# A change to a kernel

A Trainium2 kernel in raw Bass. Each change is traced through the code before it is run; then its result is given, and at the end why.

## The inputs

From the reference program:

~~~python
D_MODEL = 2048
BATCH = 1
SEQ = 512
DEPTH = 1
CHUNK = 64
D_MIX = D_MODEL
SB_HEADS = 8
SB_HEAD_DIM = 128
D_SB = SB_HEADS * SB_HEAD_DIM
POOL_WINDOWS = (2, 4, 8, 16)
POOL_GROUPS = len(POOL_WINDOWS)
D_POOL = D_MIX - D_SB
POOL_GROUP = D_POOL // POOL_GROUPS
D_IN = 4 * D_SB + 2 * D_POOL
Q_BLOCK = 128
EPS = 1e-6
kernel_name = "hybrid_stickbreak_pool_block"
_drawn_inputs = setup_inputs
def setup_inputs(seed: int = 0) -> dict:
    key = jax.random.key(seed)
    ks = jax.random.split(key, 8)
    x = jax.random.normal(ks[0], (BATCH, SEQ, D_MODEL), jnp.float32)
    pre_norm_gain = 1.0 + 0.05 * jax.random.normal(ks[1], (DEPTH, D_MODEL), jnp.float32)
    w_in = jax.random.normal(ks[2], (DEPTH, D_MODEL, D_IN), jnp.float32) * D_MODEL ** -0.5
    w_pool = jax.random.normal(ks[3], (DEPTH, POOL_GROUPS, POOL_GROUP, POOL_GROUP), jnp.float32) * POOL_GROUP ** -0.5
    pool_scale = 1.0 + 0.1 * jax.random.normal(ks[4], (DEPTH, D_POOL), jnp.float32)
    w_out = jax.random.normal(ks[5], (DEPTH, D_MIX, D_MODEL), jnp.float32) * D_MIX ** -0.5
    post_norm_gain = 1.0 + 0.05 * jax.random.normal(ks[6], (DEPTH, D_MODEL), jnp.float32)
    return {"x": x, "pre_norm_gain": pre_norm_gain, "w_in": w_in, "w_pool": w_pool,
            "pool_scale": pool_scale, "w_out": w_out, "post_norm_gain": post_norm_gain}
def setup_inputs(seed=0):
    import zlib
    import numpy as np
    out = dict(_drawn_inputs(seed))
    spreads = {}
    factors = {}
    for name, (base, spread) in spreads.items():
        noise = np.random.default_rng([zlib.crc32(name.encode()), seed]).standard_normal(out[name].shape)
        drawn = base * np.exp(spread * noise) if base else spread * noise
        out[name] = __import__('jax').numpy.asarray(drawn.astype(out[name].dtype))
    for name, factor in factors.items():
        out[name] = (out[name] * factor).astype(out[name].dtype)
    return out
~~~

## The kernel

This version passes the check below. Parts that the changes do not touch are left out, as marked.

~~~python
from contextlib import ExitStack
import concourse.bass as bass
from concourse import mybir
F32 = mybir.dt.float32
F32R = mybir.dt.float32r
ACT = mybir.ActivationFunctionType
ALU = mybir.AluOpType
AX_X = mybir.AxisListType.X
P = 128
BANK = 512
SEQ = 512
D = 2048
# ... lines 13 to 17 left out
WINDOWS = (2, 4, 8, 16)
MAX_WINDOW = WINDOWS[-1]
TT = SEQ // P
# ... lines 21 to 35 left out
KH = KT // 2
OPERAND = KH * SEQ
QUARTER = KH * P
# ... lines 39 to 45 left out
RAW_SLOTS = 7
HI_SLOTS = 3
# ... lines 48 to 57 left out
PAIRS = KH // 2
PARTS = {"A": PAIRS // 2, "B": PAIRS}
LATE = [("A", 0, 0), ("A", 0, 1)]
LATE += [("A", p, q) for q in range(PARTS["A"]) for p in (1, 2, 6)]
LATE += [("A", p, q) for p in (4, 5, 3) for q in range(PARTS["A"])]
LATE += [("B", p, q) for q in range(PAIRS) for p in (0, 1, 2, 6)]
LATE += [("B", p, q) for p, q in ((4, 0), (4, 1), (3, 0), (4, 2), (4, 3), (3, 1), (3, 2), (3, 3))]
LATE += [("B", 5, q) for q in range(PAIRS)]
# ... lines 66 to 69 left out
SPLIT_ORDER = list(range(LAST - PAIRS)) + [t for q in range(PAIRS) for t in (LAST - PAIRS + q, LAST + q)]
# ... lines 71 to 76 left out
BLOCKS = len(COLUMNS)
A0, A1, B0, B1 = range(1, BLOCKS)
def late_end(g, p):
    return LATE_OF[g, p, PARTS[g] - 1]
def step_of(u, p):
    return V_STEPS + PRODUCTS * u + p
def half_slot(j):
    return ROLE[LAST_UNIT][j % RAW_SLOTS]
def late_slot(t):
    r = t % LATE_SLOTS
    return half_slot(r + 1) if r < RAW_SLOTS else r
def slot_turns():
# ... lines 89 to 93 left out
    for i in range(1, V_STEPS):
        lands(("v", i), i % RAW_SLOTS)
# ... lines 96 to 104 left out
def hybrid_layer(nc, xT, x, pre_gain, w_v, w_heads, w_pool, pool_scale, w_out, post_gain, out):
    with ExitStack() as ctx:
        def sb(name, shape, dt=F32, scope=ctx):
            return scope.enter_context(nc.sbuf_tensor(name, shape, dt))
        def sem(name):
            return ctx.enter_context(nc.semaphore(name))
        with ExitStack() as early:
            fill = sb("fill", [P, P], scope=early)
        with ExitStack() as early:
            sb("x_rows_pad", [P, 5 * OPERAND], scope=early)
            x_rows = sb("x_rows", [P, TT * D], scope=early)
        a_ops = sb("a_ops", [P, PRODUCTS * OPERAND], F32R)
        mix = sb("mix", [P, KT * SEQ])
        with ExitStack() as heads:
            raw = sb("raw", [P, RAW_SLOTS * QUARTER], scope=heads)
# ... lines 120 to 128 stand in the diff
        rstd_col = sb("rstd_col", [P, TT])
        ss_col = sb("ss_col", [P, TT])
        ms_col = sb("ms_col", [P, TT])
        neg_half = sb("neg_half", [P, 1])
        ones_col = sb("ones_col", [P, 1])
        pre_gain_col = sb("pre_gain_col", [P, KT])
        pool_scale_col = sb("pool_scale_col", [P, 2 * GROUPS])
        count_fix = sb("count_fix", [P, GROUPS * MAX_WINDOW])
        positions = sb("positions", [P, MAX_WINDOW])
        out_ss = sb("out_ss", [P, TT * BLOCKS])
# ... lines 139 to 142 left out
        with ExitStack() as values:
            x_hi = [sb(f"x_hi{i}", [P, SEQ], F32R, values) for i in range(X_SLOTS)]
            x_lo = [sb("x_lo0", [P, SEQ], F32R, values)]
            sum1 = sb("sum1", [P, SEQ], scope=values)
            sum2 = sb("sum2", [P, SEQ], scope=values)
            x_lo += [sb(f"x_lo{i}", [P, SEQ], F32R, values) for i in range(1, X_SLOTS)]
            rstd_rows = sb("rstd_rows", [P, SEQ], scope=values)
        with ExitStack() as outs:
            o_hi3 = sb("o_hi3", [P, CHUNK], F32R, outs)
            o_lo3 = sb("o_lo3", [P, CHUNK], F32R, outs)
        with ExitStack() as outs:
            post_gain_rows = sb("post_gain_rows", [P, D], scope=outs)
            with ExitStack() as more:
                raw_more = sb("raw_more", [P, 2 * QUARTER], scope=more)
            raw_more_lo = sb("raw_more_lo", [P, 2 * QUARTER], F32R, outs)
        with ExitStack() as heads:
            tri_lo = sb("tri_lo", [P, TRI_COLS], F32R, heads)
            tri_hi = sb("tri_hi", [P, TRI_COLS], F32R, heads)
        with ExitStack() as heads:
            tri = sb("tri", [P, TRI_COLS], scope=heads)
        with ExitStack() as heads:
# ... lines 164 to 169 left out
        with ExitStack() as heads:
            sb("q_pad", [P, SEQ], scope=heads)
            q_raw = sb("q_raw", [P, SEQ], scope=heads)
            sb("k_pad", [P, SEQ], scope=heads)
            k_raw = sb("k_raw", [P, SEQ], scope=heads)
            wp_raw = sb("wp_raw", [P, 2 * P], scope=heads)
        sb("tri_kept", [P, 2 * TRI_COLS])
        v_hi = sb("v_hi", [P, SEQ], F32R)
        v_lo = sb("v_lo", [P, SEQ], F32R)
        with ExitStack() as heads:
            cumsum = sb("cumsum", [P, MAX_WINDOW + SEQ], scope=heads)
            work = sb("work", [P, SEQ], scope=heads)
        sb("cumsum_pad", [P, MAX_WINDOW])
        mixed_hi = sb("mixed_hi", [P, SEQ], F32R)
        with ExitStack() as heads:
# ... lines 185 to 190 stand in the diff
        gate_work = sb("gate_work", [P, SEQ])
        with ExitStack() as heads:
            later_lo = sb("later_lo", [P, HALF], F32R, heads)
            later_hi = sb("later_hi", [P, HALF], F32R, heads)
        with ExitStack() as heads:
            later_sum = sb("later_sum", [P, HALF], scope=heads)
        later = {1: (later_sum[:, :], later_hi[:, :], later_lo[:, :]),
                 0: (first_sum[:, :], mixed_hi[:, 0:WIDTH[1]], mixed_lo[:, 0:WIDTH[1]])}
        p1_neg = sb("p1_neg", [P, SEQ])
        ps = ctx.enter_context(nc.psum_tensor("ps", [P, 8 * BANK], F32))
# ... lines 201 to 206 left out
        V_BANK = ((ACC, ACC + 1, 2, 0), (1, Y, POOL, POOL + 1))
        def product_bank(g):
            return bank(ACC + g % 2)
        def rows_bank(s):
            return bank(ACC + s)
        A_BANK = {0: 0, 2: 0, 5: 0, 1: 1, 3: 1, 6: 2, 4: 3}
        def a_bank(p):
            return bank(A_BANK[p])
        def a_tile(p, i):
# ... lines 216 to 221 stand in the diff
        gain_loaded = sem("gain_loaded")
        scale_loaded = sem("scale_loaded")
        rows_gain_loaded = sem("rows_gain_loaded")
        x_loaded = [sem(f"x_loaded{i}") for i in range(V_STEPS)]
        w0_loaded = [sem(f"w0_loaded{i}") for i in range(2)]
        raw_loaded = [sem(f"raw_loaded{i}") for i in range(LATE_SLOTS)]
        x_rows_loaded = [sem(f"x_rows_loaded{i}") for i in range(TT)]
        wp_loaded = sem("wp_loaded")
        out_stored = sem("out_stored")
# ... lines 231 to 307 left out
        s_summed = sem("s_summed")
        s_hi_done = sem("s_hi_done")
        s_split = sem("s_split")
# ... lines 311 to 314 left out
        late_done = sem("late_done")
# ... lines 316 to 318 left out
        a_kept = sem("a_kept")
        a_joined = sem("a_joined")
# ... lines 321 to 343 left out
        def a_rows(i, dc):
            at = (KH + 4 * i) * SEQ
            a, b = COLUMNS[dc]
            return by_token_tile(mix[:, at:at + 4 * SEQ])[:, :, a:b]
# ... lines 348 to 350 left out
        ROW_TILES += [(2, A0), (3, A0), (2, A1), (3, A1), (0, A0), (1, A0), (0, A1), (1, A1)]
# ... lines 352 to 356 left out
        def late_raw(t, lo=False):
            slot = late_slot(t)
            if slot < RAW_SLOTS:
                return raw_slot(raw_lo if lo else raw, slot)
            if slot < RAW_SLOTS + 2:
                return raw_slot(raw_more_lo if lo else raw_more, slot - RAW_SLOTS)
            return (raw_last_lo if lo else raw_last)[:, :]
        def late_weights_of(g, col, half, q):
            if g == "A":
                chunk = w_out[KK + half * PARTS["A"] + q].rearrange("p (k c) -> p k c", k=KC)
                return chunk[:, :, col * HALF:(col + 1) * HALF]
            q += half * PAIRS
            a = q % 2 * QUARTER
            return w_out[KK * (2 + col) + q // 2][:, a:a + QUARTER]
        def late_place(t):
            raw_t = late_raw(t)
            return raw_t.rearrange("p (k c) -> p k c", k=KC) if LATE[t][0] == "A" else raw_t
# ... lines 374 to 378 left out
        SUMS = {("A", q): 2 * q + 1 for q in range(PARTS["A"])}
        SUMS.update({("B", q): 2 * (PARTS["A"] + q) + 1 for q in range(PAIRS)})
# ... lines 381 to 397 left out
        def raw_slot(t, slot):
            return t[:, slot * QUARTER:(slot + 1) * QUARTER]
        def hi_slot(g):
            return w_hi[:, g % HI_SLOTS * QUARTER:(g % HI_SLOTS + 1) * QUARTER]
        def late_hi(t):
            if t < LAST:
                return hi_slot(t)
            a = OP_AT[1] * OPERAND + (t - LAST) * QUARTER
            return a_ops[:, a:a + QUARTER]
        def step_slot(g):
            if g < V_STEPS:
                return g % RAW_SLOTS
# ... lines 410 to 438 left out
        def p2_copy(u):
            return cumsum[:, MAX_WINDOW:] if u % UNIT_KINDS == 0 else unit_tiles(u)[1]
        block = ctx.enter_context(nc.Block())
        @block.sync
        def _(sp):
# ... lines 444 to 452 left out
            def load_v(i):
                if i >= RAW_SLOTS:
                    sp.wait_ge(step_done, i - RAW_SLOTS + 1)
                slot = i % RAW_SLOTS
# ... lines 457 to 480 left out
            def load_b(u, p):
                n1, n2 = unit_chunks(u)
                n = n1 if p in (0, 1, 5) else n2
                a = QUARTER if p in (3, 5) else 0
                slot = ROLE[u][p]
                sp.dma_start(raw_slot(raw, slot),
                             w_heads[n][:, a:a + QUARTER]).then_inc(raw_loaded[slot], 16)
# ... lines 488 to 503 left out
            def load_half(j):
                slot = half_slot(j)
                a = j % 2 * QUARTER
                sp.dma_start(raw_slot(raw, slot),
                             w_out[OUT_KK[j // 2]][:, a:a + QUARTER]).then_inc(raw_loaded[slot], 16)
            def load_late(t):
                if t < LATE_STEPS:
                    dst, src = late_place(t), late_base(t)
                else:
                    n = t - LATE_STEPS
                    a = n % 2 * QUARTER
                    dst, src = late_raw(t), x[ROW_ORDER[n // 2]][:, a:a + QUARTER]
                sp.dma_start(dst, src).then_inc(raw_loaded[late_slot(t)], 16)
            for j in range(RAW_SLOTS):
                sp.wait_ge(step_done, step_of(LAST_UNIT, j) + 1)
                load_half(j)
            sp.wait_ge(o_split, 1)
            load_half(RAW_SLOTS)
            for t in range(RAW_SLOTS - 1):
                sp.wait_ge(o_split, t + 2)
                load_late(t)
# ... lines 525 to 534 stand in the diff
                sp.wait_ge(late_done, t - LATE_SLOTS + 1)
                load_late(t)
                if t == LATE_STEPS - 1:
                    sp.wait_ge(late_done, late_end("B", 2) + 1)
                    for s in TAIL_ROWS:
                        sp.dma_start(tail_rows(s, 0, D), x[s]).then_inc(tail_loaded[s], 16)
            stored = 0
            for s in ROW_ORDER:
                for a, b in FINAL:
                    stored += 1
# ... lines 545 to 548 left out
        def _(act):
            act.dma_start(pre_gain_col[:, :], pre_gain).then_inc(gain_loaded, 16)
            act.preload_act_table_set("natural_log_exp_and_others")
            def x_hi_of(i):
# ... lines 553 to 556 left out
                act.activation(x_hi[i % X_SLOTS][:, :], mix_tile(k), ACT.Copy,
                               scale=pre_gain_col[:, k:k + 1]).then_inc(x_hi_done, 1)
            def w_hi_of(g):
# ... lines 560 to 563 left out
                elif p in (0, 3, 5):
                    act.wait_ge(raw_loaded[slot], TURN[u, p])
                elif p == 1:
                    act.wait_ge(t1_summed, 16 * (u + 1))
                elif p == 4:
# ... lines 569 to 571 left out
                if g >= HI_SLOTS:
                    act.wait_ge(step_done, g - HI_SLOTS + 1)
                act.activation(hi_slot(g), raw_slot(raw, slot), ACT.Copy).then_inc(w_hi_done, 1)
# ... lines 575 to 588 left out
            def a_hi_of(q, op):
                dst = operand(0, op, q)
                if op in (A11, A12, A22):
                    act.wait_ge(hn_done, 4 * (q + 1))
                    half, tok = {A11: (0, 0), A12: (1, 0), A22: (1, 1)}[op]
                    act.activation(dst, pairs(mix, q, half, tok), ACT.Copy).then_inc(a_hi_done, 1)
                    return
                act.wait_ge(a_summed, 4 * q + (R1, S2, S3, S4).index(op) + 1)
                if op == S3:
                    act.activation(dst, pairs(mix, q, 0, 1), ACT.Copy).then_inc(a_hi_done, 1)
                else:
                    act.activation(dst, split3((sum2 if op == S2 else sum1)[:, :]),
                                   ACT.Copy).then_inc(a_hi_done, 1)
            def v_drain(g, s):
# ... lines 603 to 609 left out
                act.activation(dst, bank(V_BANK[g][s]).rearrange("p (h d) -> p h d", h=KC), ACT.Copy,
# ... lines 611 to 614 left out
            act.activation(w_hi[:, 0:BANK], raw[:, 0:BANK], ACT.Copy).then_inc(w0_hi_done, 1)
            act.wait_ge(w0_loaded[1], 16)
            act.activation(w_hi[:, BANK:2 * BANK], raw[:, BANK:2 * BANK], ACT.Copy).then_inc(w_hi_done, 1)
# ... lines 618 to 628 left out
            for i in range(2, V_STEPS):
                if i == 2:
                    act.wait_ge(rstd_turned, 1)
                    for to in (2, 3):
                        for q in range(QUADRANTS):
                            act.activation(rstd_part(to, q), turned_part(q), ACT.Copy).then_inc(rstd_spread, 1)
# ... lines 635 to 653 left out
            def copy_out(u, p):
# ... lines 655 to 657 left out
                if p == 0:
                    if r in (2, 4):
                        act.wait_ge(v_ready, h + 1)
                    act.activation(p0_copy(u), src, ACT.Copy).then_inc(copied, 1)
                elif p == 1:
                    if u > 0:
                        act.wait_ge(folded, 3 * u)
                    act.activation(p1_neg[:, :], src, ACT.Copy, scale=-1.0).then_inc(copied, 1)
                elif p == 2:
                    if r in (2, 4):
                        act.wait_ge(u_mixed, h + 1)
                    act.activation(p2_copy(u), src, ACT.Copy, scale=-1.0).then_inc(copied, 1)
                else:
                    act.wait_ge(folded, 3 * u + 3)
                    act.activation(unit_tiles(u)[0][:, HALF:SEQ], src[:, HALF:SEQ],
                                   ACT.Copy).then_inc(copied, 1)
            def k_hi_of(h, u):
                act.wait_ge(folded, 3 * u + 2)
                act.activation(k_hi[:, :], k_raw[:, :], ACT.Copy).then_inc(qk_hi_done, 1)
            def q_hi_of(h, u):
                act.wait_ge(combined, 4 * u + 4)
                act.activation(q_hi[:, :], q_raw[:, :], ACT.Copy, scale=SCALE).then_inc(qk_hi_done, 1)
# ... lines 680 to 687 left out
            def softplus_hi_of(h):
# ... lines 689 to 691 left out
                act.activation(tri_hi[:, :], tri[:, :], ACT.Copy).then_inc(softplus_hi, 1)
            def later_copy_of(h, u):
# ... lines 694 to 698 left out
                act.activation(later[0][0][:, 0:P], tri[:, START[1]:START[1] + P],
                               ACT.Copy).then_inc(later_copied, 1)
                act.wait_ge(folded, 3 * u + 2)
                act.activation(later[1][0][:, 0:P], tri[:, START[2]:START[2] + P],
                               ACT.Copy).then_inc(later_copied, 1)
            def later_hi_of(h):
# ... lines 705 to 707 left out
                for n, b in enumerate((1, 0)):
                    act.wait_ge(later_summed, 2 * h + n + 1)
                    act.activation(later[b][1], later[b][0], ACT.Copy).then_inc(later_hi_done, 1)
# ... lines 711 to 713 left out
            def weights_hi_of(h):
                act.wait_ge(weights_masked, 2 * h + 2)
                act.activation(tri_hi[:, :], tri[:, :], ACT.Copy).then_inc(weights_hi, 1)
            def v_hi_of(h):
# ... lines 718 to 721 left out
                act.activation(v_hi[:, :], mix_tile(h), ACT.Copy).then_inc(v_hi_done, 1)
# ... lines 723 to 741 left out
            def mixed_hi_of(z):
                act.wait_ge(u_mixed, z + 1)
                act.activation(mixed_hi[:, :], work[:, :], ACT.Copy).then_inc(mixed_hi_done, 1)
            def wp_hi_of(z):
                act.wait_ge(wp_loaded, 16 * (z + 1))
                act.activation(wp_hi[:, :], wp_raw[:, :], ACT.Copy).then_inc(wp_hi_done, 1)
            def mix_hi_of(k):
# ... lines 749 to 753 left out
                act.activation(mix_part(k, 0), mix_tile(k), ACT.Copy).then_inc(mix_hi_done, 1)
            def o_hi_of(n):
                if n < OUT_SLOTS - 1:
                    act.wait_ge(step_done, step_of(LAST_UNIT, 4 + n) + 1)
                elif n == OUT_SLOTS - 1:
# ... lines 759 to 761 left out
                for b in range(2):
                    j = 2 * n + b
                    act.wait_ge(raw_loaded[half_slot(j)], TURN["half", j])
                    act.activation(out_weights(0, n % OUT_SLOTS)[:, b * QUARTER:(b + 1) * QUARTER],
                                   raw_slot(raw, half_slot(j)), ACT.Copy).then_inc(o_hi_done, 1)
# ... lines 767 to 873 left out
            def s_hi_of(q, op):
                act.wait_ge(o_chunk_done, op)
                if op == 3:
                    act.wait_ge(s_summed, 3 * PAIRS + 2 * q + 2)
                    src = sum_pair(o_sum[q % 2])
                else:
                    act.wait_ge(s_summed, 3 * q + op)
                    src = sum_pair(o_sum[op - 1])
                act.activation(s_operand(0, op, q), src, ACT.Copy).then_inc(s_hi_done, 1)
            def s3_hi_of(q):
                act.wait_ge(o_chunk_done, KK)
                act.wait_ge(s_summed, 3 * q + 3)
                act.activation(s3_operand(0, q), mix_pair(q, 0, 1), ACT.Copy).then_inc(s3_hi_done, 1)
            def late_hi_of(t):
                g, p, q = LATE[t]
                if p == 1:
                    act.wait_ge(late_t1[g, q], 16)
                elif p == 4:
                    act.wait_ge(late_t3[g, q], 16)
                elif p in (2, 6):
                    act.wait_ge(late_summed, SUMS[g, q] + (2, 6).index(p))
                else:
# ... lines 896 to 903 stand in the diff
                    act.wait_ge(late_done, late_end("B", 1) + 1)
                act.activation(late_hi(t), late_raw(t), ACT.Copy).then_inc(late_hi_done, 1)
            def rows_square(s, dc):
                n = rows_count(s, dc)
                if dc == 0:
                    act.wait_ge(*((rows_done, s + 1) if s < TT - 1 else (o_chunk_done, KK)))
                    src = rows_bank(s)
                elif (s, dc) in A_FIRST and dc == A1:
                    act.wait_ge(late_done, late_end("A", 3) + 1)
                    src = a_tile(3, s)
                elif dc in (A0, A1):
                    act.wait_ge(a_joined, 5 if (s, dc) in A_FIRST else 3 if dc == A0 else 4)
                    src = rows_tile_of(s, dc)
                elif s < 2 and dc == B0:
                    act.wait_ge(c11_done, s + 1)
                    src = form_bank(5, s)
                elif s < 2:
                    act.wait_ge(late_done, late_end("B", 3) + 1)
                    src = form_bank(3, s)
                else:
                    act.wait_ge(joined, 6 + B_SECOND.index((s, dc)) + 1)
                    src = rows_tile_of(s, dc)
                if n > 1:
                    act.wait_ge(rows_squared, n - 1)
                at = ss_at(s, dc)
                junk = work[:, 0:COLUMNS[dc][1] - COLUMNS[dc][0]]
                if (s, dc) == (LAST_ROW, B0):
                    act.wait_ge(root_set, 1)
                    act.activation(cumsum[:, 0:BANK + 1], last_tile, ACT.Square, scale=float(D) ** -0.5,
                                   accum_out=out_ms[:, s:s + 1]).then_inc(rows_squared, 1)
                elif (s, dc) in ((0, A1), (0, B1)):
                    act.activation(junk, src, ACT.Square, scale=not_first[:, 0:1],
                                   accum_out=out_ss[:, at:at + 1]).then_inc(rows_squared, 1)
                else:
# ... lines 938 to 948 stand in the diff
                                   scale=-1.0).then_inc(a_kept, 1)
            def keep_of(p, i):
                if p == 0:
                    act.wait_ge(late_done, late_end("B", 0) + 1)
                else:
                    act.wait_ge(joined, 2 + i + 1)
                act.wait_ge(s3_split, PAIRS)
                if p == 0:
                    act.activation(rows_tile_of(i, B1), form_bank(0, i), ACT.Copy).then_inc(kept, 1)
                else:
                    act.activation(rows_tile_of(2 + i, B1), form_bank(1, i), ACT.Copy,
                                   scale=-1.0).then_inc(kept, 1)
# ... lines 961 to 981 stand in the diff
                    a_keep_of(1)
                if t == late_end("A", 4) + 1:
                    for tile in A_SECOND:
                        rows_square(*tile)
                if t == late_end("A", 3) + 1:
                    for tile in A_FIRST:
                        rows_square(*tile)
                if t == late_end("B", 0) + 1:
                    keep_of(0, 0)
                    keep_of(0, 1)
                if t == late_end("B", 6) + 1:
                    keep_of(1, 0)
                    keep_of(1, 1)
                if t == late_end("B", 4) + 1:
                    for tile in B_SECOND:
                        rows_square(*tile)
            for tile in ROW_TILES[-4:]:
                rows_square(*tile)
        @block.vector
        def _(dve):
# ... lines 1002 to 1021 left out
            def w_sum(u, p):
# ... lines 1023 to 1032 left out
                dve.tensor_tensor(raw_slot(raw, ROLE[u][p]), raw_slot(raw, ROLE[u][a]),
                                  raw_slot(raw, ROLE[u][b]), ALU.add).then_inc(w_summed, 1)
# ... lines 1035 to 1085 left out
            for i in (1, 2, 3):
                x_lo_of(i)
                w_lo_of(i)
                if i == 2:
# ... lines 1090 to 1092 left out
                    for g, w in enumerate(WINDOWS):
                        dve.tensor_scalar(count_fix[:, g * MAX_WINDOW:(g + 1) * MAX_WINDOW],
# ... lines 1095 to 1099 left out
            dve.tensor_scalar(ms_col[:, :], ss_col[:, :], 1.0 / D, EPS, ALU.mult,
                              ALU.add).then_inc(ms_ready, 1)
# ... lines 1102 to 1136 left out
            def fold_c22(u):
# ... lines 1138 to 1140 left out
                dve.tensor_tensor(n2[:, HALF:SEQ], p1_neg[:, 0:HALF], p1_neg[:, HALF:SEQ],
                                  ALU.add).then_inc(folded, 1)
            def combine(u, p):
# ... lines 1144 to 1147 left out
                if p == 3:
# ... lines 1149 to 1155 left out
                    dve.tensor_tensor(n2[:, 0:HALF], n2[:, 0:HALF], n2[:, HALF:SEQ],
                                      ALU.add).then_inc(folded, 1)
                elif p == 4:
# ... lines 1159 to 1161 left out
                elif p == 5:
                    kept = p0_copy(u)
                    dve.tensor_tensor(kept, kept, src, ALU.add).then_inc(combined, 1)
# ... lines 1165 to 1167 left out
                    dve.tensor_tensor(n1[:, 0:HALF], kept[:, 0:HALF], kept[:, HALF:SEQ],
                                      ALU.add).then_inc(folded, 1)
                else:
                    dve.wait_ge(copied, 4 * u + 4)
                    dve.tensor_tensor(n1[:, HALF:SEQ], src[:, 0:HALF], n1[:, HALF:SEQ],
                                      ALU.add).then_inc(combined, 1)
# ... lines 1174 to 1181 left out
            def softplus_of(h):
                dve.wait_ge(z_ln, h + 1)
                dve.scalar_tensor_tensor(tri[:, :], scores, 0.0, tri[:, :],
                                         ALU.max, ALU.add).then_inc(softplus_done, 1)
            def later_sum_of(h, u):
# ... lines 1187 to 1191 left out
                dve.tensor_tensor(second[:, P:], tri[:, START[2] + P:START[2] + WIDTH[2]],
                                  tri[:, START[3]:START[3] + P], ALU.add).then_inc(later_summed, 1)
# ... lines 1194 to 1197 left out
                dve.tensor_tensor(first[:, P:], tri[:, START[1] + P:START[1] + WIDTH[1]], second,
                                  ALU.add).then_inc(later_summed, 1)
# ... lines 1200 to 1230 left out
            def u_window_of(z):
# ... lines 1232 to 1241 left out
                dve.tensor_tensor_scan(cumsum[:, MAX_WINDOW:], ones_col[:, 0:1].to_broadcast([P, SEQ]),
                                       src, 0.0, ALU.mult, ALU.add).then_inc(u_summed, 1)
                lagged = MAX_WINDOW - WINDOWS[z // 2]
                dve.wait_ge(u_summed, z + 1)
                dve.tensor_tensor(work[:, :], cumsum[:, MAX_WINDOW:], cumsum[:, lagged:lagged + SEQ],
                                  ALU.subtract).then_inc(u_window, 1)
            def u_mixed_of(z):
                i = z // 2
                dve.wait_ge(u_window, z + 1)
                dve.tensor_tensor(work[:, 0:MAX_WINDOW], work[:, 0:MAX_WINDOW],
                                  count_fix[:, i * MAX_WINDOW:(i + 1) * MAX_WINDOW],
# ... lines 1253 to 1276 left out
            def o_lo_of(n):
                for b in range(2):
                    j = 2 * n + b
                    cols = slice(b * QUARTER, (b + 1) * QUARTER)
# ... lines 1281 to 1285 left out
            for u in range(UNITS):
# ... lines 1287 to 1289 left out
                for p in range(PRODUCTS):
# ... lines 1291 to 1303 left out
                    if u == 0 and p == 1:
                        dve.memset(cumsum[:, 0:MAX_WINDOW], 0.0).then_inc(vec_const, 1)
# ... lines 1306 to 1399 left out
            def s_sums(q):
# ... lines 1401 to 1405 left out
                else:
                    dve.wait_ge(s_split, 2 * q)
                a11, a21 = mix_pair(q, 0, 0), mix_pair(q, 0, 1)
                dve.tensor_tensor(sum_pair(o_sum[0]), mix_pair(q, 1, 1), a21,
                                  ALU.subtract).then_inc(s_summed, 1)
                dve.wait_ge(s_summed, 3 * q + 1)
                dve.scalar_tensor_tensor(sum_pair(o_sum[1]), sum_pair(o_sum[0]), -1.0, a11,
                                         ALU.mult, ALU.subtract).then_inc(s_summed, 1)
                dve.tensor_tensor(a21, a11, a21, ALU.subtract).then_inc(s_summed, 1)
            def s4_sums(q):
                t = sum_pair(o_sum[q % 2])
                dve.wait_ge(s_split, 2 * PAIRS + max(q - 1, 0))
                dve.tensor_tensor(t, mix_pair(q, 1, 1), mix_pair(q, 1, 0), ALU.subtract).then_inc(s_summed, 1)
                dve.wait_ge(s_summed, 3 * PAIRS + 2 * q + 1)
                dve.tensor_tensor(t, t, mix_pair(q, 0, 1), ALU.add).then_inc(s_summed, 1)
            def s_lo_of(q, op):
                dve.wait_ge(s_hi_done, 2 * PAIRS + q + 1 if op == 3 else 2 * q + op)
                src = o_sum[q % 2] if op == 3 else o_sum[op - 1]
                dve.tensor_tensor(s_operand(1, op, q), sum_pair(src), s_operand(0, op, q).bitcast(F32),
                                  ALU.subtract).then_inc(s_split, 1)
            def s3_lo_of(q):
                dve.wait_ge(s3_hi_done, q + 1)
                dve.tensor_tensor(s3_operand(1, q), mix_pair(q, 0, 1), s3_operand(0, q).bitcast(F32),
                                  ALU.subtract).then_inc(s3_split, 1)
            def late_lo_of(t):
                dve.wait_ge(late_hi_done, SPLIT_AT[t] + 1)
                dve.tensor_tensor(late_raw(t, True), late_raw(t), late_hi(t).bitcast(F32),
                                  ALU.subtract).then_inc(late_split, 1)
            def late_sum(g, p, q):
# ... lines 1435 to 1440 left out
                dve.tensor_tensor(late_raw(t), late_raw(t), late_raw(t - 1), ALU.add).then_inc(late_summed, 1)
            def rows_gain(s, dc):
                gain = post_gain_rows[:, COLUMNS[dc][0]:COLUMNS[dc][1]]
                dst = rows_tile_of(s, dc)
                last = 1 if s < 2 and dc == A1 else s
                dve.wait_ge(rows_squared, rows_count(last, dc))
                if dc == 0:
                    src = rows_bank(s)
                elif s < 2 and dc == A1:
                    src = a_tile(3, s)
                elif s < 2 and dc == B0:
                    src = form_bank(5, s)
                elif s < 2 and dc == B1:
                    src = form_bank(3, s)
                else:
                    src = dst
                if s < 2 and dc in (A1, B1):
                    dve.scalar_tensor_tensor(dst, src, neg_not_first[:, 0:1] if s == 0 else -1.0, gain,
                                             ALU.mult, ALU.mult).then_inc(rows_free, 1)
                else:
                    dve.tensor_tensor(dst, src, gain, ALU.mult).then_inc(rows_free, 1)
            def a_join_h():
                dve.wait_ge(late_done, late_end("A", 2) + 1)
                dve.wait_ge(a_kept, 2)
                p1 = by_token_tile(a_bank(1))
                dve.tensor_tensor(p1, p1, a_rows(1, A0), ALU.add).then_inc(a_joined, 1)
            def a_join_f():
                dve.wait_ge(late_done, late_end("A", 6) + 1)
                dve.wait_ge(a_joined, 1)
                f = a_rows(1, A0)
                dve.tensor_tensor(f, by_token_tile(a_bank(6)), f, ALU.add).then_inc(a_joined, 1)
            def a_join_second():
                dve.wait_ge(late_done, late_end("A", 4) + 1)
                dve.wait_ge(a_joined, 2)
                dve.wait_ge(a_kept, 3)
                f, g, p4 = a_rows(1, A0), a_rows(1, A1), by_token_tile(a_bank(4))
                dve.tensor_tensor(f, p4, f, ALU.add).then_inc(a_joined, 1)
                dve.tensor_tensor(g, g, p4, ALU.subtract).then_inc(a_joined, 1)
# ... lines 1479 to 1486 stand in the diff
                e = rows_tile_of(i, B1)
                dve.tensor_tensor(e, form_bank(2, i), e, ALU.add).then_inc(joined, 1)
            def join_f(i):
                dve.wait_ge(late_done, late_end("B", 6) + 1)
                dve.tensor_tensor(rows_tile_of(2 + i, B0), form_bank(6, i), rows_tile_of(i, B1),
                                  ALU.add).then_inc(joined, 1)
            def join_h(i):
                dve.wait_ge(late_done, late_end("B", 1) + 1)
                dve.wait_ge(joined, i + 1)
                dve.tensor_tensor(form_bank(1, i), form_bank(1, i), rows_tile_of(i, B1),
                                  ALU.add).then_inc(joined, 1)
            def join_second(i):
                dve.wait_ge(late_done, late_end("B", 4) + 1)
# ... lines 1500 to 1502 left out
                dve.tensor_tensor(f, form_bank(4, i), f, ALU.add).then_inc(joined, 1)
                dve.tensor_tensor(g, g, form_bank(4, i), ALU.subtract).then_inc(joined, 1)
            def row_mean(s):
                dve.wait_ge(rows_squared, rows_count(s, B1))
                dve.tensor_reduce(out_ms[:, s:s + 1], out_ss[:, BLOCKS * s:BLOCKS * (s + 1)], AX_X,
                                  ALU.add).then_inc(out_summed, 1)
                dve.wait_ge(out_summed, s - 1)
                dve.tensor_scalar(out_ms[:, s:s + 1], out_ms[:, s:s + 1], 1.0 / D, EPS, ALU.mult,
                                  ALU.add).then_inc(out_ms_ready, 1)
            for q in range(PAIRS):
# ... lines 1513 to 1525 stand in the diff
                    late_sum(g, 2, q)
                if p == 2:
                    late_sum(g, 6, q)
                if t == late_end("B", 2) + 1:
                    join_e2(0)
# ... lines 1531 to 1541 stand in the diff
                    a_join_f()
                if t == late_end("A", 4) + 1:
                    a_join_second()
                if t == late_end("A", 5) + 1:
                    a_join_c11()
                    for tile in A_SECOND:
                        rows_gain(*tile)
                if t == late_end("A", 3) + 1:
                    for tile in A_FIRST:
                        rows_gain(*tile)
                if t == late_end("B", 2) + 1:
                    join_h(0)
                    join_h(1)
                if t == late_end("B", 6) + 1:
                    join_f(0)
                    join_f(1)
                if t == late_end("B", 4) + 1:
                    join_second(0)
                    join_second(1)
                if t + 2 >= LAST - PAIRS:
                    late_lo_of(t + 2 + PAIRS)
            for tile in B_SECOND:
                rows_gain(*tile)
            row_mean(2)
            row_mean(3)
            def row_final(s):
# ... lines 1568 to 1571 left out
                for a, b in FINAL:
# ... lines 1573 to 1575 left out
                    else:
                        t = LATE_STEPS + 2 * n + a // QUARTER
                        dve.wait_ge(raw_loaded[late_slot(t)], TURN["late", t])
                        residual = late_raw(t)[:, a % QUARTER:a % QUARTER + b - a]
                    rows = rows_part(s, a, b)
                    dve.scalar_tensor_tensor(rows, rows, out_rstd[:, s:s + 1], residual,
                                             ALU.mult, ALU.add).then_inc(final_done, 1)
            row_final(2)
            for i in range(2):
                rows_gain(i, B1)
            row_final(3)
            for n, s in enumerate(TAIL_ROWS):
                dve.tensor_reduce(out_ms[:, s:s + 1], out_ss[:, BLOCKS * s:BLOCKS * s + BLOCKS - 1], AX_X,
                                  ALU.add).then_inc(out_summed, 1)
                dve.wait_ge(out_summed, 2 + 2 * n + 1)
                dve.tensor_scalar(out_ms[:, s:s + 1], out_ms[:, s:s + 1], D * EPS, None,
                                  ALU.add).then_inc(out_summed, 1)
# ... lines 1593 to 1595 left out
            dve.tensor_scalar(out_ms[:, s:s + 1], out_ss[:, BLOCKS * (s + 1) - 1:BLOCKS * (s + 1)],
                              out_ms[:, s:s + 1], 1.0 / D, ALU.add,
                              ALU.mult).then_inc(out_ms_ready, 1)
            rows_gain(s, B0)
# ... lines 1600 to 1603 left out
            rows_gain(LAST_ROW, B0)
            row_final(LAST_ROW)
        @block.gpsimd
        def _(pool):
            pool.iota(positions[:, :], [[1, MAX_WINDOW]], base=1, channel_multiplier=0,
# ... lines 1609 to 1623 left out
            def add_b(u, p, done):
                slot = ROLE[u][p]
                a = 0 if p == 1 else QUARTER
# ... lines 1627 to 1629 left out
                pool.dma_start(raw_slot(raw, slot), w_heads[unit_chunks(u)[1]][:, a:a + QUARTER],
                               accum_op=ALU.add).then_inc(done, 16)
# ... lines 1632 to 1649 left out
            def add_late(g, p, q):
                t = LATE_OF[g, p, q]
                pool.wait_ge(raw_loaded[late_slot(t)], TURN["late", t])
                pool.dma_start(late_place(t), late_weights_of(g, 1, int(p == 4), q),
                               accum_op=ALU.add).then_inc((late_t1 if p == 1 else late_t3)[g, q], 16)
# ... lines 1655 to 1673 left out
        def _(pe):
# ... lines 1675 to 1680 left out
            def values_step(i):
                slot = i % RAW_SLOTS
# ... lines 1683 to 1893 left out
            def form_tile(t, i):
                _, p, q = LATE[t]
                for k in range(2):
                    cols = slice(k * BANK, (k + 1) * BANK)
                    mm = three(form_bank(p, i), form_operand(p, 2 * q + k, i),
                               (late_hi(t)[:, cols], late_raw(t, True)[:, cols]),
                               p in (0, 1, 2, 4, 6) and q == 0 and k == 0,
                               p in (3, 4, 5, 6) and q == PAIRS - 1 and k == 1)
                return mm
            def a_step(t):
                _, p, q = LATE[t]
                pe.wait_ge(late_split, SPLIT_AT[t] + 1)
                if q == 0:
                    if p == 1:
                        pe.wait_ge(s_split, 2 * PAIRS)
                    if p == 2:
                        pe.wait_ge(s_split, 2 * PAIRS)
                        pe.wait_ge(a_kept, 1)
                    if p == 3:
                        pe.wait_ge(s_split, 3 * PAIRS)
                        pe.wait_ge(a_kept, 3)
                    if p == 4:
                        pe.wait_ge(s3_split, PAIRS)
                        pe.wait_ge(y_free, HEADS)
                    if p == 5:
                        pe.wait_ge(a_kept, 2)
                for i in range(2):
                    for k in range(KC):
                        cols = slice(k * HALF, (k + 1) * HALF)
                        mm = three(a_tile(p, i), form_operand(p, KC * q + k, i),
                                   (late_hi(t)[:, cols], late_raw(t, True)[:, cols]),
                                   p in (0, 1, 4, 5, 6) and q == 0 and i == 0 and k == 0,
                                   p in (2, 3, 4, 5, 6) and q == PARTS["A"] - 1 and k == KC - 1)
                mm.then_inc(late_done, 1)
            def b_step(t):
                _, p, q = LATE[t]
                pe.wait_ge(late_split, SPLIT_AT[t] + 1)
                if q == 0:
# ... lines 1932 to 1935 left out
                    if p in (2, 6):
                        pe.wait_ge(a_joined, 5)
# ... lines 1938 to 1943 left out
                form_tile(t, 1).then_inc(late_done, 1)
# ... lines 1945 to 1987 left out
~~~

## The check

Each version is built for the chip and then run in the instruction-level simulator with its race detector on. The run must end, and the outputs must be finite and agree with the reference within bounds. A version can fail by a data race, a semaphore race, a deadlock, NaN or inf, wrong values, a read of memory that it has not written, or a refusal by the build. The simulator fills memory that was never written with NaN and refuses most reads of bytes that still belong to an earlier tile.

## Change 1, to the kernel above

~~~diff
--- before.py
+++ after.py
@@ -120,9 +120,6 @@
         with ExitStack() as heads:
             raw_lo = sb("raw_lo", [P, RAW_SLOTS * QUARTER], F32R, heads)
         sb("raw_kept", [P, RAW_SLOTS * QUARTER])
-        with ExitStack() as outs:
-            sb("w_hi_pad", [P, (HI_SLOTS - 1) * QUARTER], scope=outs)
-            o_sum = [sb(f"o_sum{i}", [P, SEQ], scope=outs) for i in range(2)]
         w_hi = sb("w_hi", [P, HI_SLOTS * QUARTER], F32R)
         neg_tri = sb("neg_tri", [P, P], F32R)
         neg_ones = sb("neg_ones", [P, P], F32R)
@@ -185,6 +182,8 @@
             first_sum = sb("first_sum", [P, WIDTH[1]], scope=heads)
         mixed_lo = sb("mixed_lo", [P, SEQ], F32R)
         with ExitStack() as outs:
+            o_sum = [sb(f"o_sum{i}", [P, SEQ], scope=outs) for i in range(2)]
+        with ExitStack() as outs:
             raw_last = sb("raw_last", [P, QUARTER], scope=outs)
         with ExitStack() as outs:
             raw_last_lo = sb("raw_last_lo", [P, QUARTER], F32R, outs)
@@ -216,6 +215,7 @@
             return a_bank(p)[:, i * HALF:(i + 1) * HALF]
         def by_token_tile(t):
             return t.rearrange("p (i c) -> p i c", i=2)
+        a_first = cumsum[:, MAX_WINDOW:]
         FORM_BANK = {0: ACC, 5: ACC, 1: ACC + 2, 3: ACC + 2, 2: 0, 4: 0, 6: 2}
         def form_bank(p, i):
             return bank(FORM_BANK[p] + i)
@@ -525,10 +525,10 @@
             sp.wait_ge(o_split, OUT_HALVES)
             load_late(RAW_SLOTS - 1)
             sp.wait_ge(o_chunk_done, KK)
+            load_late(RAW_SLOTS)
+            load_late(RAW_SLOTS + 1)
             sp.dma_start(post_gain_rows[:, :],
                          post_gain.partition_broadcast(P)).then_inc(rows_gain_loaded, 16)
-            load_late(RAW_SLOTS)
-            load_late(RAW_SLOTS + 1)
             sp.wait_ge(s_split, 3 * PAIRS)
             load_late(RAW_SLOTS + 2)
             for t in range(LATE_SLOTS, LATE_STEPS + 4):
@@ -896,8 +896,6 @@
                     act.wait_ge(raw_loaded[late_slot(t)], TURN["late", t])
                 if t < HI_SLOTS:
                     act.wait_ge(step_done, STEPS)
-                    if t == HI_SLOTS - 1:
-                        act.wait_ge(s_split, 3 * PAIRS)
                 elif t < LAST:
                     act.wait_ge(late_done, t - HI_SLOTS + 1)
                 else:
@@ -938,11 +936,13 @@
                     act.activation(junk, src, ACT.Square,
                                    accum_out=out_ss[:, at:at + 1]).then_inc(rows_squared, 1)
             def a_keep_of(p):
-                if p in (0, 2):
-                    act.wait_ge(late_done, late_end("A", p) + 1)
-                    if p == 0:
-                        act.wait_ge(s_summed, 5 * PAIRS)
-                    act.activation(a_rows(p // 2, A0), by_token_tile(a_bank(p)), ACT.Copy).then_inc(a_kept, 1)
+                if p == 0:
+                    act.wait_ge(late_done, late_end("A", 0) + 1)
+                    act.activation(a_first, a_bank(0), ACT.Copy).then_inc(a_kept, 1)
+                elif p == 2:
+                    act.wait_ge(late_done, late_end("A", 2) + 1)
+                    act.wait_ge(s_summed, 5 * PAIRS)
+                    act.activation(a_rows(1, A0), by_token_tile(a_bank(2)), ACT.Copy).then_inc(a_kept, 1)
                 else:
                     act.wait_ge(a_joined, 1)
                     act.activation(a_rows(1, A1), by_token_tile(a_bank(1)), ACT.Copy,
@@ -961,21 +961,23 @@
             for q in range(PAIRS):
                 s_hi_of(q, 1)
                 s_hi_of(q, 2)
-            for q in range(PAIRS):
-                s_hi_of(q, 3)
-                if q < 2:
-                    late_hi_of(q)
+            late_hi_of(0)
+            late_hi_of(1)
             for t in range(LAST - 2):
+                if t == late_end("A", 0) + 1:
+                    a_keep_of(0)
                 late_hi_of(t + 2)
                 if t + 2 >= LAST - PAIRS:
                     late_hi_of(t + 2 + PAIRS)
                 if t == 0:
-                    for s in range(TT):
-                        rows_square(s, 0)
-                if t == late_end("A", 0) + 1:
-                    a_keep_of(0)
-                if t < PAIRS:
-                    s3_hi_of(t)
+                    for q in range(PAIRS):
+                        s_hi_of(q, 3)
+                if t in (1, 2):
+                    rows_square(2 * t - 2, 0)
+                    rows_square(2 * t - 1, 0)
+                if t in (3, 4):
+                    s3_hi_of(2 * t - 6)
+                    s3_hi_of(2 * t - 5)
                 if t == late_end("A", 2) + 1:
                     a_keep_of(2)
                 if t == late_end("A", 6) + 1:
@@ -1479,8 +1481,8 @@
             def a_join_c11():
                 dve.wait_ge(late_done, late_end("A", 5) + 1)
                 dve.wait_ge(a_kept, 1)
-                e = a_rows(0, A0)
-                dve.tensor_tensor(e, by_token_tile(a_bank(5)), e, ALU.add).then_inc(a_joined, 1)
+                dve.tensor_tensor(a_rows(0, A0), by_token_tile(a_bank(5)), by_token_tile(a_first),
+                                  ALU.add).then_inc(a_joined, 1)
             def join_e2(i):
                 dve.wait_ge(late_done, late_end("B", 2) + 1)
                 dve.wait_ge(kept, i + 1)
@@ -1513,13 +1515,9 @@
                 s_sums(q)
                 s_lo_of(q, 1)
                 s_lo_of(q, 2)
-            for q in range(PAIRS):
-                s4_sums(q)
-                s_lo_of(q, 3)
-                if q < 2:
-                    late_lo_of(q)
+            late_lo_of(0)
+            late_lo_of(1)
             dve.memset(half, 0.5).then_inc(half_set, 1)
-            dve.wait_ge(rows_gain_loaded, 16)
             for t in range(LAST - 2):
                 g, p, q = LATE[t + 2]
                 if p == 1:
@@ -1531,11 +1529,19 @@
                     join_e2(1)
                 late_lo_of(t + 2)
                 if t == 0:
-                    dve.wait_ge(s_summed, 5 * PAIRS)
-                    for s in range(TT):
-                        rows_gain(s, 0)
-                if t < PAIRS:
-                    s3_lo_of(t)
+                    s4_sums(0)
+                    for q in range(1, PAIRS):
+                        s4_sums(q)
+                        s_lo_of(q - 1, 3)
+                    s_lo_of(PAIRS - 1, 3)
+                if t in (3, 4):
+                    s3_lo_of(2 * t - 6)
+                    s3_lo_of(2 * t - 5)
+                if 4 <= t < 4 + TT:
+                    if t == 4:
+                        dve.wait_ge(s_summed, 5 * PAIRS)
+                        dve.wait_ge(rows_gain_loaded, 16)
+                    rows_gain(t - 4, 0)
                 if t == late_end("A", 2) + 1:
                     a_join_h()
                 if t == late_end("A", 6) + 1:
~~~

### Trace

1. The diff hunk by hunk.
   - `o_sum` leaves the pad over `w_hi` and is allocated after `mixed_lo`, in a scope that closes before `raw_last`.
   - `a_first = cumsum[:, MAX_WINDOW:]` is a new name.
   - SP: `load_late(RAW_SLOTS)` and the next one go ahead of the gain load.
   - `late_hi_of`: the wait `s_split, 3 * PAIRS` at t = 2 goes.
   - `a_keep_of(0)` writes `a_first` with no `s_summed` wait; `a_keep_of(2)` gains that wait.
   - ACT: `late_hi_of(0)`, `(1)` run before any op-3 split; `a_keep_of(0)` precedes `late_hi_of(t + 2)`; `s_hi_of(q, 3)` is at t = 0, `rows_square(s, 0)` at t = 1, 2, `s3_hi_of` at t = 3, 4.
   - `a_join_c11` reads `a_first` and writes `a_rows(0, A0)`.
   - DVE: `late_lo_of(0)`, `(1)` come first; s4 work moves to t = 0, `s3_lo_of` to t = 3, 4, `rows_gain(s, 0)` to t = 4..7; the gain wait moves to t = 4.

2. Numbers. KT = 16, so KH = 8, QUARTER = 1024 words, PAIRS = 4, PARTS A = 2. LATE is A0 at 0, 1; A1, A2, A6 at 2, 3, 4 and 5, 6, 7; A4 at 8, 9; A5 at 10, 11; A3 at 12, 13; B from 14 to 41. Hence `late_end` is 1 for A0, 5 for A1, 6 for A2, 7 for A6, 11 for A5. `LAST` is left out; the four B5 steps at the end suggest 38.

3. New home of `o_sum`. It is 2 × 512 words, 4096 bytes. `raw_last` is 1024 words at the same start, and `gate_work` (2048 bytes) followed by `later_lo`/`later_hi`, then `p1_neg` (2048 bytes), cover the same 4096. No growth. Can `raw_last` land on live sums? SP holds `load_late(RAW_SLOTS + 2)`, t = 9, behind `sp.wait_ge(s_split, 3 * PAIRS)` = 12, and the twelfth increment is the last `s_lo_of(q, 3)`. Each lo waits for its hi through `s_hi_done`, so both readers are finished.

4. Can the first `s_sums` write hit a live `gate_work`, `p1_neg` or `later`? The lines around `s_sums(0)`'s first wait and the gate code are left out. `p1_neg` is read by DVE folds after ACT's `copied`; `later_hi` and `later_lo` serve the heads. `s_sums` reads finished mix tiles, whose making depends on those phases, and DVE issues the sums after the unit loop. The printed lines show no later user of the three names. Nothing contradicts the placement, though the exact wait is unseen.

5. `w_hi` slot 2. With `o_sum` gone, `late_hi_of(2)` needs only the last head-phase reader: `act.wait_ge(step_done, STEPS)`, kept for t < 3. The output weights wait for `step_of(LAST_UNIT, 4 + n)`, the pattern of freed operands, and slots 0 and 1 already took only this wait. The removed wait protected the alias alone.

6. Order of the op-3 sums. `s4_sums(0)` waits for s_split 8, reached by eight ops 1 and 2. Then q = 1: `s4_sums(1)` waits 8, writes `o_sum[1]`; `s_lo_of(0, 3)` makes 9. q = 2: `s4_sums(2)` waits 9, overwrites `o_sum[0]`, whose hi and lo readers are done. q = 3: waits 10, supplied by `s_lo_of(1, 3)`. Last lo makes 12. ACT's waits are s_summed 14, 16, 18, 20; DVE's are s_hi_done 9..12. ACT's q = 2 needs s_summed 18 from `s4_sums(2)`, which needs s_lo(0), which needs only ACT's q = 0. No cycle.

7. ACT and DVE heads of the loop. At t = 0 ACT's `late_hi_of(2)` waits for `late_t1`, an add DMA whose source load SP issues on `o_split`; DVE's `late_lo_of(2)` waits for late_hi_done 3; then both enter step 6. At t = 1 ACT's `late_hi_of(3)` uses the sum DVE made at t = 0. At t = 2 `a_keep_of(0)` waits for late_done 2: PE steps 0 and 1 need late_split 1 and 2, both issued before the loop. `late_hi_of(4)` follows, with its sum from DVE t = 1. At t = 3 `late_hi_of(5)` needs late_done 3; PE step 2 needs s_split 8 and late_split 3. These close.

8. Does PE starting steps 0 and 1 earlier break bank 0? ACT's `late_hi_of(0)` and DVE's `late_lo_of(0)` remain behind all head work of their engines, and PE takes `late_split`. Step 3 (A2) accumulates on A0 in bank 0 and has `pe.wait_ge(a_kept, 1)`, so the saved copy is taken first, with no bank collision. The Trainium skill's PSUM page says different engines on the same bank and quadrant collide; here the wait separates them, and steps 2 and 4 use banks 1 and 2.

9. `a_first`. It is 512 words, equal to `a_bank(0)`. Its bytes are those of `mixed_hi` (pad 16 words, then 512) after `cumsum` closes. Users of both, `p2_copy`, the pool windows, `later[0]` and pool mixing, belong to earlier phases. `junk` goes to `work`, another range. The final Square writes `cumsum[:, 0:BANK + 1]`, but ACT has by then waited for a_joined 5 in the A_SECOND tiles, and the fifth join is `a_join_c11` (h 1, f 2, second 3 and 4). `a_join_c11` has one PSUM and one SBUF input, all [128, 2, 256], and waits a_kept 1: legal and ordered.

10. Destination of that join: `a_rows(0, A0)` lies in mix half 1. Was ACT's dropped `s_summed` wait needed there? The writer is now DVE at t = 12, after its own `dve.wait_ge(s_summed, 5 * PAIRS)` at t = 4. `a_keep_of(2)`, which still writes half 1 from ACT, gained the wait. Closed.

11. `rows_gain(s, 0)` at t = 4..7 keeps first place in `rows_free`; the A_SECOND gains start at t = 12. ACT squares in order 0, 1, 2, 3, so `rows_squared` counts hold. Does B0 at step 14 overwrite the row banks? The `b_step` waits are partly left out, but step 14 needs `late_lo_of(14)`, DVE t = 12, behind all four gains. The gain load has no dependence on t = 4: SP issues it after `o_chunk_done` and two waitless loads.

12. `s3_hi_of` and `s3_lo_of` pairs: t = 3 gives 0, 1 and t = 4 gives 2, 3. DVE runs them before `rows_gain(0, 0)`; the earlier order already let that gain precede them, and `keep_of` still waits for s3_split 4. PE step 8 takes s3_split 4 too. ACT t = 7 waits late_done 7, PE step 6, whose lo is DVE t = 4; no cycle.

13. No fault is found in the printed lines. The riskiest access is the first `o_sum` write over `gate_work` and `p1_neg`, whose entry wait is left out; on exit, `sp.wait_ge(s_split, 3 * PAIRS)` closes it. Next is `a_first`, closed by `pe.wait_ge(a_kept, 1)` and the a_joined 5 wait. The forecast is a pass, with a data race as the residual risk.

Verdict before the run: it passes the check (chance of passing: 82 in 100).

### Result

The version failed with a data race.

~~~text
RaceCondition: Single-core race (core 0)
WRITE(cumsum) without proper synchronization with prior op WRITE(raw_more) that updates raw_loaded8 to 16, but this WRITE only waited on raw_loaded8 >= 0. The prior op is SDMA packets on HWDGE queue of SP (qSPDynamicHW) engines 0,1,2,3,4,5,6,7,8,9,10,11,12,13,14,15 (#162 on engine 0).
Prior Instruction I-347 :  SP DMACopy out=[dt.float32@raw_more_set+1024:[[2048, 128], [256, 4], [1, 256]]] in=[dt.float32@w_out_set+1048832:[[512, 512], [1, 1], [1, 256]]] queue=qSPDynamicHW mode=Copy oob_is_err=True cce_op=AluOpType.bypass single_packet=False ant_dge_precooked=False  update:S[raw_loaded8]+=16
Current Instruction I-1785 : ACT Activation wait:S[late_done]>=2 out=[dt.float32@cumsum_set+16:[[528, 128], [1, 512]]] in=[dt.float32@ps_set:[[4096, 128], [1, 512]], 0, 1, 0] func=ActivationFunctionType.Copy  update:S[a_kept]++1
~~~

## Trying a fix

The message sets ACT's `a_keep_of(0)` write to `cumsum` (`late_done` 2) against SP's t = 8 load into the second half of `raw_more` (`raw_loaded8` 16). `outs` puts `post_gain_rows` at words 0 to 2047 and `raw_more` at 2048 to 4095, from one base. With a likely `TRI_COLS` of 1280, `tri_kept`, `v_hi` and `v_lo` end at 3584, so `a_first` is 3600 to 4111, inside slot 8. The change's alias `a_first` would destroy weights before they are split, and a wait for the load would not help: slot 8 stays in rotation. The bytes must be free until `a_join_c11`. `a_rows(0, A0)` is: its last mix readers end by `s_summed` 20, which ACT has already awaited in `s_hi_of(3, 3)` at t = 0. The moved `o_sum` starts at 4624, above `raw_more`.

~~~diff
--- before.py
+++ after.py
@@ -216,5 +216,4 @@
         def by_token_tile(t):
             return t.rearrange("p (i c) -> p i c", i=2)
-        a_first = cumsum[:, MAX_WINDOW:]
         FORM_BANK = {0: ACC, 5: ACC, 1: ACC + 2, 3: ACC + 2, 2: 0, 4: 0, 6: 2}
         def form_bank(p, i):
@@ -939,5 +938,6 @@
                 if p == 0:
                     act.wait_ge(late_done, late_end("A", 0) + 1)
-                    act.activation(a_first, a_bank(0), ACT.Copy).then_inc(a_kept, 1)
+                    act.wait_ge(s_summed, 5 * PAIRS)
+                    act.activation(a_rows(0, A0), by_token_tile(a_bank(0)), ACT.Copy).then_inc(a_kept, 1)
                 elif p == 2:
                     act.wait_ge(late_done, late_end("A", 2) + 1)
@@ -1482,6 +1482,6 @@
                 dve.wait_ge(late_done, late_end("A", 5) + 1)
                 dve.wait_ge(a_kept, 1)
-                dve.tensor_tensor(a_rows(0, A0), by_token_tile(a_bank(5)), by_token_tile(a_first),
-                                  ALU.add).then_inc(a_joined, 1)
+                e = a_rows(0, A0)
+                dve.tensor_tensor(e, by_token_tile(a_bank(5)), e, ALU.add).then_inc(a_joined, 1)
             def join_e2(i):
                 dve.wait_ge(late_done, late_end("B", 2) + 1)
~~~

The kept tile no longer touches slot 8, and `s_summed` 20 orders its write after the mix reads. DVE supplies that count at its t = 0, before ACT reaches t = 2, so no cycle arises. No space or semaphore count changes. The residual risk is a second race from the earlier PE start, the delayed gains or the new `o_sum` place, whose guarding lines are partly left out. Chance of passing: 85 in 100.

The patched version passed the check.

The patched version passes, which bears out dropping `a_first`, though `TRI_COLS` stayed an inference; it was not run on a chip. "inside slot 8" is false: on that count slot 8 ends at word 4095 and `a_first` at 4111, so 496 of 512 words overlap. The patch cures the fault and gives up only `a_first`; the restored wait adds no order, since ACT has already awaited `s_summed` 20 in `s_hi_of(3, 3)` at t = 0.

## Why change 1 failed

The rule comes from the message: a write must be ordered with an earlier DMA write of the same bytes. Order alone would not help where both values are live: `late_lo_of(8)` writes `raw_more_lo`, the same bytes, before `a_join_c11` reads `a_first`. Before the change the saved product stood in `mix`, outside the slots that late loads refill. By the code a chip would be harmed too: most of the saved product is lost whichever write comes first, and part of step 8's weights as well if the load lands before the copy (not run).

The trace in hindsight. Step 9 went wrong: "`a_first`. … Its bytes are those of `mixed_hi` … Users of both … belong to earlier phases." It compared the bytes with names allocated after `cumsum` closed, but not with closed scopes placed earlier from a lower base. Adding the printed shapes, D + 2 * QUARTER against `tri_kept`, `v_hi`, `v_lo`, would have shown the overlap, with TRI_COLS inferred from the block widths, which are not printed.

Step 13 called `a_first` closed by `pe.wait_ge(a_kept, 1)` and the `a_joined` 5 wait; the first protects bank 0 only, and of the writes into `cumsum` the second orders only the later Square. Neither concerns the load into `raw_more`.

Step 9 also said the A_SECOND squares wait for `a_joined` 5. The code gives A_SECOND 3 or 4; `5 if (s, dc) in A_FIRST` belongs to A_FIRST.

Steps 3 to 7 on `o_sum` and the reordering agree with the patched version, which keeps those changes and passes.

To carry over. When a scratch tile is reused in a later phase, add up its byte range and compare it with every tile placed from the same base, closed scopes included, then ask which accesses of those tiles, DMA loads and in-place splits among them, touch those bytes between the first write and the last read, and what orders the ones outside that span.
